# A change to a kernel

A Trainium2 kernel in Tile. Each change is traced through the code before it is run; then its result is given, and at the end why.

## The inputs

From the reference program:

~~~python
D_MODEL = 2048
BATCH = 1
SEQ = 256
DEPTH = 1
RET_H = 4
RET_DK = 256
RET_DV = 256
RET_W = RET_H * RET_DK
HG_H = 8
HG_DK = 128
HG_DV = 128
HG_W = HG_H * HG_DK
CHUNK = 128
IN_SIZES = [RET_W] * 4 + [HG_W] * 4 + [D_MODEL] * 2
IN_COLS = sum(IN_SIZES)
D_FF = 5632
CONV_W = 3
ROPE_BASE = 10000.0
NORM_EPS = 1e-6
HEAD_EPS = 1e-5
kernel_name = "hybrid_retention_hgrn2_convffn_adaln"
_drawn_inputs = setup_inputs
def setup_inputs(seed: int = 0) -> dict:
    key = jax.random.key(seed)
    ks = jax.random.split(key, 20)
    f32 = jnp.float32
    L = DEPTH
    nrm = lambda k, shape, scale: jax.random.normal(k, shape, f32) * scale
    x = nrm(ks[0], (BATCH, SEQ, D_MODEL), 1.0)
    c = nrm(ks[1], (BATCH, D_MODEL), 1.0)
    offset = jax.random.randint(ks[2], (BATCH, 1), 0, 1024, dtype=jnp.int32)
    positions = offset + jnp.arange(SEQ, dtype=jnp.int32)[None, :]
    return {
        "x": x,
        "c": c,
        "positions": positions,
        "w_ada": nrm(ks[3], (L, D_MODEL, 6 * D_MODEL), D_MODEL ** -0.5),
        "b_ada": nrm(ks[4], (L, 6 * D_MODEL), 0.01),
        "g_norm1": 1.0 + nrm(ks[5], (L, D_MODEL), 0.01),
        "w_in": nrm(ks[6], (L, D_MODEL, IN_COLS), D_MODEL ** -0.5),
        "w_ret_o": nrm(ks[7], (L, RET_H * RET_DV, D_MODEL), (RET_H * RET_DV) ** -0.5),
        "w_hg_o": nrm(ks[8], (L, HG_H * HG_DV, D_MODEL), (HG_H * HG_DV) ** -0.5),
        "w_out": nrm(ks[9], (L, D_MODEL, D_MODEL), D_MODEL ** -0.5),
        "hg_lb": nrm(ks[10], (L + 1, HG_W), 1.0),
        "g_norm2": 1.0 + nrm(ks[11], (L, D_MODEL), 0.01),
        "w_up": nrm(ks[12], (L, D_MODEL, 2 * D_FF), D_MODEL ** -0.5),
        "conv_w": nrm(ks[13], (L, CONV_W, 2 * D_FF), CONV_W ** -0.5),
        "conv_b": nrm(ks[14], (L, 2 * D_FF), 0.01),
        "w_down": nrm(ks[15], (L, D_FF, D_MODEL), D_FF ** -0.5),
        "g_final": 1.0 + nrm(ks[16], (D_MODEL,), 0.01),
    }
def setup_inputs(seed=0):
    import zlib
    import numpy as np
    out = dict(_drawn_inputs(seed))
    spreads = {}
    factors = {'b_ada': 3.334,
     'g_norm1': 8.0,
     'hg_lb': 3.11,
     'g_norm2': 8.0,
     'conv_b': 8.0,
     'g_final': 5.79}
    for name, (base, spread) in spreads.items():
        noise = np.random.default_rng([zlib.crc32(name.encode()), seed]).standard_normal(out[name].shape)
        drawn = base * np.exp(spread * noise) if base else spread * noise
        out[name] = __import__('jax').numpy.asarray(drawn.astype(out[name].dtype))
    for name, factor in factors.items():
        out[name] = (out[name] * factor).astype(out[name].dtype)
    return out
~~~

## The kernel

This version passes the check below. Parts that the changes do not touch are left out, as marked.

~~~python
import math
from collections import deque
from contextlib import ExitStack
import numpy as np
import concourse.bass as bass
import concourse.tile as tile
from concourse import mybir
from concourse._compat import with_exitstack
from concourse.masks import make_identity
F32 = mybir.dt.float32
F32R = mybir.dt.float32r
I32 = mybir.dt.int32
AF = mybir.ActivationFunctionType
ALU = mybir.AluOpType
P = 128
D = 2048
T = 256
NT = T // P
KT = D // P
RH, RD = 4, 256
HH, HD = 8, 128
W1 = 1024
FF = 5632
FT = FF // P
# ... lines 25 to 31 stand in the diff
ROWS = (C_HI, C_HI + G, C_RV, C_RV + G)
GW = 2 * G
LEVELS = (64, 32, 16, 8, 4, 2, 1)
TWO_PI = 2.0 * math.pi
def _two_pi_parts():
    a = np.float32(6.28125)
    b = np.float32(round((TWO_PI - float(a)) * 2**18) / 2**18)
    c = np.float32(TWO_PI - float(a) - float(b))
    return float(a), float(b), float(c)
class Kernel:
    def __init__(self, ctx, tc, a):
        self.tc, self.nc, self.a = tc, tc.nc, a
        self.consts = ctx.enter_context(tc.tile_pool(name="consts", bufs=1))
        self.wp = ctx.enter_context(tc.tile_pool(name="wp", bufs=1))
        self.sb = ctx.enter_context(tc.tile_pool(name="sb", bufs=1))
        self.ps = ctx.enter_context(tc.tile_pool(name="ps", bufs=1, space=bass.MemoryType.PSUM))
        self.back = [deque(), deque()]
        self.rate = [0.0, 0.0]
        self.credit = [0.0, 0.0]
        self.n = 0
    def blk(self, shape, dtype=F32, name="b"):
        self.n += 1
        return self.sb.tile(shape, dtype, name=f"{name}_{self.n}", tag="k4", bufs=27)
    def s2(self, shape, dtype=F32, name="m"):
        self.n += 1
# ... lines 57 to 72 stand in the diff
    def pace(self, q, us, steps):
        self.rate[q] = us / steps
        self.credit[q] = 0.0
    def turn(self, q):
        try:
            return next(self.back[q][0])
        except StopIteration:
            self.back[q].popleft()
            return 0.0
    def pump(self, part=1.0):
        for q in (1, 0):
            if not self.back[q]:
                self.credit[q] = 0.0
                continue
            self.credit[q] += self.rate[q] * part
            while self.back[q] and self.credit[q] > 0:
                self.credit[q] -= self.turn(q)
    def finish(self, *gens):
        for q in (1, 0):
            while any(g is b for b in self.back[q] for g in gens):
                self.turn(q)
    def load(self, src, m, w):
        self.n += 1
        raw = self.wp.tile([P, m, w], F32, name=f"raw_{self.n}", tag="raw", bufs=8)
        self.nc.sync.dma_start(out=raw, in_=src)
        return raw
    def split(self, raw, i, m):
        nc = self.nc
        w = raw.shape[2]
        self.n += 1
        wh = self.wp.tile([P, m, w], F32R, name=f"wh_{self.n}", tag="wh", bufs=4)
        wl = self.wp.tile([P, m, w], F32R, name=f"wl_{self.n}", tag="wl", bufs=4)
        nc.scalar.activation(wh, raw[:, i : i + m, :], AF.Copy)
        nc.vector.tensor_tensor(wl, raw[:, i : i + m, :], wh.bitcast(F32), ALU.subtract)
        return wh, wl
    def pieces(self, src, kts):
        for k in range(0, kts, 2):
            m = min(2, kts - k)
            raw = self.load(src[:, k : k + m, :], m, G)
            wh, wl = self.split(raw, 0, m)
            yield [(k + j, wh[:, j, :], wl[:, j, :]) for j in range(m)]
    def mm_rows(self, ps, act, wh, wl, first, last):
        nc = self.nc
# ... lines 116 to 148 stand in the diff
        make_identity(nc, self.ident)
        self.ones = c.tile([P, P], F32, name="ones")
        nc.vector.memset(self.ones, 1.0)
        self.eps1 = c.tile([P, 1], F32, name="eps1")
        nc.vector.memset(self.eps1, NORM_EPS)
        self.eps2 = c.tile([P, 1], F32, name="eps2")
        nc.vector.memset(self.eps2, HEAD_EPS)
        self.halfpi = c.tile([P, 1], F32, name="halfpi")
        nc.vector.memset(self.halfpi, math.pi / 2)
        self.sc = c.tile([P, D], F32, name="sc")
        for u in range(2):
            row = self.blk([1, GW], name="crow")
            nc.scalar.dma_start(out=row, in_=a["c"][:, u * GW : (u + 1) * GW])
            nc.scalar.activation(row, row, AF.Silu)
            nc.gpsimd.partition_broadcast(self.sc[:, u * GW : (u + 1) * GW], row)
    def small_loads(self):
        nc, a, c = self.nc, self.a, self.consts
        def ld(name, shape, dt=F32):
            t = c.tile(shape, dt, name=name)
            nc.gpsimd.dma_start(out=t, in_=a[name])
            return t
        self.badaT = ld("badaT", [P, 6, KT])
        self.gn1 = ld("gn1", [P, KT])
        self.gn2 = ld("gn2", [P, KT])
        self.gf = ld("gf", [P, KT])
# ... lines 174 to 177 left out
        self.convw = ld("convw", [P, 4, 2 * FT])
    def rstd(self, ss, n, eps, cols, name="rs"):
        nc = self.nc
        r = self.small([P, cols], name=name)
        nc.scalar.activation(r, ss, AF.Sqrt, bias=eps, scale=1.0 / n)
        nc.vector.reciprocal(r, r)
        return r
    def load_x(self):
        out = [self.blk([P, 4, T], name="xT") for _ in range(4)]
        for i in range(4):
            self.nc.sync.dma_start(out=out[i], in_=self.a["xT"][:, 4 * i : 4 * i + 4, :])
        return out
# ... lines 190 to 207 stand in the diff
        nc.vector.tensor_tensor(sq[0][:, :2, :], sq[0][:, :2, :], sq[0][:, 2:, :], ALU.add)
# ... lines 209 to 239 stand in the diff
    def trig(self):
        nc, c = self.nc, self.consts
        self.cos = c.tile([P, T], F32, name="cos")
        self.sin = c.tile([P, T], F32, name="sin")
        pos = self.s1([P, T], I32, name="pos")
        nc.gpsimd.dma_start(out=pos, in_=self.a["pos"].to_broadcast([P, T]))
        ang = self.s1([P, T], name="ang")
        n = self.s1([P, T], name="n")
        nc.vector.tensor_copy(ang, pos)
        nc.vector.tensor_scalar(ang, ang, self.freq, None, ALU.mult)
        magic = 12582912.0
        nc.vector.tensor_scalar(n, ang, 1.0 / TWO_PI, magic, ALU.mult, ALU.add)
        nc.vector.tensor_scalar(n, n, magic, None, ALU.subtract)
        yield 1.0
        for part in _two_pi_parts():
            nc.vector.scalar_tensor_tensor(ang, n, -part, ang, ALU.mult, ALU.add)
# ... lines 256 to 258 left out
        nc.scalar.activation(self.cos, n, AF.Sin, bias=self.halfpi, scale=-1.0)
        yield 1.3
    def lower_bound(self):
        nc, c = self.nc, self.consts
        self.lb = c.tile([P, HH], F32, name="lb")
        self.lb1 = c.tile([P, HH], F32, name="lb1")
        m = self.small([P, HH], name="lbm", bufs=1)
        e = self.small([P, 2, HH], name="lbe", bufs=1)
        nc.vector.tensor_tensor(m, self.lbT[:, 0, :], self.lbT[:, 1, :], ALU.max)
        for i in range(2):
            nc.vector.tensor_tensor(e[:, i, :], self.lbT[:, i, :], m, ALU.subtract)
        nc.scalar.activation(e, e, AF.Exp)
        nc.vector.tensor_tensor(m, e[:, 0, :], e[:, 1, :], ALU.add)
        nc.vector.reciprocal(m, m)
        nc.vector.tensor_tensor(self.lb, e[:, 0, :], m, ALU.mult)
        nc.vector.tensor_scalar(self.lb1, self.lb, -1.0, 1.0, ALU.mult, ALU.add)
        yield 1.0
    def to_T(self, src, b):
        ps = self.po()
        for j in range(2):
# ... lines 279 to 320 stand in the diff
        for h in range(4):
            nc.tensor.matmul(ps[:, h * P : (h + 1) * P], lhsT=ke[:, h, :], rhs=qe[:, h, :], start=True, stop=True)
        a01 = self.s2([P, 4, P], name="a01")
        nc.scalar.activation(a01, ps.rearrange("p (h t) -> p h t", h=4), AF.Copy)
        for c in range(2):
            ps = self.po()
            for h in range(4):
                nc.tensor.matmul(ps[:, h * P : (h + 1) * P], lhsT=k[:, h, c * P : (c + 1) * P], rhs=q[:, h, c * P : (c + 1) * P], start=True, stop=True)
            nc.vector.copy_predicated(at[:, :, c * P : (c + 1) * P], self.dmask[:, None, :].to_broadcast([P, 4, P]), ps.rearrange("p (h t) -> p h t", h=4))
            yield 0.7
        kt = self.blk([P, 4, T], name="kt")
        nc.gpsimd.memset(kt, 0.0)
        for lev, n in enumerate(LEVELS):
            def halves(z):
                return z.rearrange("p h (b n) -> p (h b) n", n=2 * n)
            bb, qq, kk, kd = halves(b), halves(q), halves(k), halves(kt)
            e = halves(self.blk([P, 4, T], name="e"))
# ... lines 338 to 346 stand in the diff
                nc.vector.tensor_tensor(kd[:, :, :n], e[:, :, :n], kk[:, :, :n], ALU.mult)
            yield 1.2
            ps = self.po()
            for h in range(4):
# ... lines 351 to 356 stand in the diff
            nc.vector.copy_predicated(dst, msk, ps.rearrange("p (h b n) -> p h b n", h=8, n=n))
            yield 0.7
        o = self.blk([P, NT, G], name="oh")
        for t in range(NT):
            ps = self.po()
            for h in range(4):
                cols = slice(h * P, (h + 1) * P)
                nc.tensor.matmul(ps[:, cols], lhsT=at[:, h, t * P : (t + 1) * P], rhs=v[:, t, cols], start=True, stop=t == 0)
                if t == 1:
                    nc.tensor.matmul(ps[:, cols], lhsT=a01[:, h, :], rhs=v[:, 0, cols], start=False, stop=True)
            ss = self.small([P, 4], name="ssh")
            sq = self.s2([P, P], name="sqh")
# ... lines 369 to 376 stand in the diff
        tmp = self.blk([P, 4, T], name="rtmp")
        cos, sin = (z[:, None, :].to_broadcast([P, 4, T]) for z in (self.cos, self.sin))
        nc.vector.tensor_tensor(tmp, src, sin, ALU.mult)
        yield 1.1
        nc.vector.tensor_tensor(src, src, cos, ALU.mult)
        yield 1.1
        s, t = (z.rearrange("p (h u) t -> p h u t", u=2) for z in (src, tmp))
        nc.vector.tensor_tensor(s[:, :, 0, :], s[:, :, 0, :], t[:, :, 1, :], ALU.subtract)
        nc.vector.tensor_tensor(s[:, :, 1, :], s[:, :, 1, :], t[:, :, 0, :], ALU.add)
        yield 1.2
    def retention(self, hb, rq, rk, v):
        nc = self.nc
        yield from self.rope(rq)
        yield from self.rope(rk)
        qT, kT = rq, rk
        st = self.blk([P, 2, 3 * P], name="st")
        decay = self.blk([P, 2, 3 * P], name="decay")
        nc.gpsimd.dma_start(out=decay, in_=self.a["decay"][:, 2 * hb : 2 * hb + 2, :])
        for h in range(2):
            ps = self.po()
            for u in range(2):
                nc.tensor.matmul(ps[:, :T], lhsT=kT[:, 2 * h + u, :P], rhs=qT[:, 2 * h + u, :], start=u == 0, stop=u == 1)
            for u in range(2):
                nc.tensor.matmul(ps[:, T : 3 * P], lhsT=kT[:, 2 * h + u, P:], rhs=qT[:, 2 * h + u, P:], start=u == 0, stop=u == 1)
            nc.vector.tensor_tensor(st[:, h, :], ps[:, : 3 * P], decay[:, h, :], ALU.mult)
            yield 0.5
        o = self.blk([P, NT, G], name="or")
        for t in range(NT):
            ps = self.po()
            st6 = self.small([P, 2, 6], name="st6")
            mv = self.small([P, 2, 2], name="mv")
            for h in range(2):
                cols = slice(h * RD, (h + 1) * RD)
                if t == 0:
                    nc.tensor.matmul(ps[:, cols], lhsT=st[:, h, :P], rhs=v[:, 0, cols], start=True, stop=True)
                else:
                    nc.tensor.matmul(ps[:, cols], lhsT=st[:, h, P:T], rhs=v[:, 0, cols], start=True, stop=False)
                    nc.tensor.matmul(ps[:, cols], lhsT=st[:, h, T:], rhs=v[:, 1, cols], start=False, stop=True)
            for h in range(2):
                nc.vector.bn_stats(st6[:, h, :], ps[:, h * RD : (h + 1) * RD])
                nc.vector.bn_aggr(mv[:, h, :], st6[:, h, :])
            r = self.rstd(mv[:, :, 1], 1, self.eps2, 2, name="rsr")
            nb = self.small([P, 2], name="nb")
            nc.vector.scalar_tensor_tensor(nb, mv[:, :, 0], -1.0, r, ALU.mult, ALU.mult)
            for h in range(2):
                cols = slice(h * RD, (h + 1) * RD)
                nc.scalar.activation(o[:, t, cols], ps[:, cols], AF.Identity, bias=nb[:, h : h + 1], scale=r[:, h : h + 1])
# ... lines 424 to 438 stand in the diff
    def run(self):
        nc, a = self.nc, self.a
        c = self.consts
        self.gate = {}
        self.constants()
        self.norm_x()
        self.small_loads()
        s1 = c.tile([P, KT], F32, name="s1")
        t1 = c.tile([P, KT], F32, name="t1")
        self.sc2 = c.tile([P, KT], F32, name="sc2")
# ... lines 449 to 560 stand in the diff
        for i in range(FT // 2):
            if i % 2 == 0:
                gT.append(self.blk([P, 4, T], name="gT"))
            self.up_group(i, h2T, gT)
        h2T = None
        self.down(gT, x1, g2)
    def squares(self, x, sqs, add):
        for u in range(2):
            sq = self.s2([P, 2, T], name="sq")
            self.nc.scalar.activation(sq, x[:, 2 * u : 2 * u + 2, :], AF.Square)
            if add and sqs:
                self.nc.vector.tensor_tensor(sqs[0], sqs[0], sq, ALU.add)
            else:
                sqs.append(sq)
# ... lines 575 to 585 stand in the diff
            for kt, wh, wl in step:
                act = h2T[kt // 2][:, kt % 2, :]
                for j in range(4):
                    cs = slice(j * P, (j + 1) * P)
                    nc.tensor.matmul(ps[j], lhsT=wh[:, cs], rhs=act, start=kt == 0, stop=False)
                    nc.tensor.matmul(ps[j][:, :T], lhsT=wl[:, cs], rhs=act[:, :T], start=False, stop=kt == KT - 1)
            self.pump(len(step) / 2)
        us = []
        for j in range(4):
            ct = 2 * i + j if j < 2 else FT + 2 * i + j - 2
            y = self.s1([P, T], name="uy")
            u = self.s1([P, T], name="u")
            nc.scalar.activation(y, ps[j][:, T:], AF.Copy)
            nc.vector.tensor_tensor(y, y, ps[j][:, :T], ALU.add)
            w = [self.convw[:, n, ct : ct + 1] for n in range(4)]
            nc.scalar.activation(u, y, AF.Identity, bias=w[3], scale=w[2])
            nc.vector.scalar_tensor_tensor(u[:, 1:], y[:, : T - 1], w[1], u[:, 1:], ALU.mult, ALU.add)
            nc.vector.scalar_tensor_tensor(u[:, 2:], y[:, : T - 2], w[0], u[:, 2:], ALU.mult, ALU.add)
            if j < 2:
                nc.scalar.activation(u, u, AF.Silu)
            us.append(u)
        for j in range(2):
            kt = 2 * i + j
            nc.vector.tensor_tensor(gT[kt // 4][:, kt % 4, :], us[j], us[2 + j], ALU.mult)
    def down(self, gT, x1, g2):
# ... lines 611 to 635 stand in the diff
            if k % 4 == 3:
                nc.sync.dma_start(out=a["out"][:, k - 3 : k + 1, :], in_=x1[k // 4])
@with_exitstack
def layer_kernel(ctx: ExitStack, tc: tile.TileContext, aps):
    Kernel(ctx, tc, aps).run()
def _pack(w):
    k, n = w.shape
    return np.ascontiguousarray(w.reshape(k // P, P, n).transpose(1, 0, 2))
def _groups(w, starts):
    return np.stack([_pack(w[:, s : s + G]) for s in starts])
def _tables():
    t = np.arange(P)
    lmask = np.zeros((P, len(LEVELS), 64), np.int32)
    for i, n in enumerate(LEVELS):
        cols = t.reshape(-1, 2, n)[:, 1, :].reshape(-1)
        lmask[:, i, :] = (t[:, None] // (2 * n) == cols[None, :] // (2 * n)) & (t[:, None] % (2 * n) < n)
    dmask = np.eye(P, dtype=np.int32)
    gamma = np.float32(1.0) - np.exp2(np.float32(-5.0) - np.arange(RH, dtype=np.float32))
# ... lines 654 to 659 left out
    return {
        "lmask": lmask,
        "dmask": dmask,
        "decay": np.ascontiguousarray(decay, dtype=np.float32),
        "freq": np.ascontiguousarray(freq.astype(np.float32).reshape(P, 1)),
    }
def _arrays(x, c, positions, w_ada, b_ada, g_norm1, w_in, w_ret_o, w_hg_o, w_out, hg_lb, g_norm2, w_up, conv_w, conv_b, w_down, g_final):
    cols = lambda v: np.ascontiguousarray(v.reshape(-1, P).T)
    wada, win, wup = w_ada[0], w_in[0], w_up[0]
    out = {
        "xT": _pack(np.ascontiguousarray(x[0].T)),
        "c": c.reshape(1, D),
        "pos": positions.reshape(1, T),
        "badaT": np.ascontiguousarray(b_ada[0].reshape(6, KT, P).transpose(2, 0, 1)),
        "gn1": cols(g_norm1[0]),
        "gn2": cols(g_norm2[0]),
        "lbT": np.ascontiguousarray(hg_lb.reshape(2, HH, P).transpose(2, 0, 1)),
        "convw": np.ascontiguousarray(np.concatenate([conv_w[0], conv_b], axis=0).reshape(4, 2 * FT, P).transpose(2, 0, 1)),
        "gf": cols(g_final),
        "wb": _groups(win, [C_HG, C_HG + G, C_RG, C_RG + G]),
        "wab": _groups(win, [z + j * G for z in (C_GB, C_GA) for j in range(4)]),
        "whg": _groups(w_hg_o[0], [j * G for j in range(4)]),
        "wret": _groups(w_ret_o[0], [j * G for j in range(4)]),
        "wout": _groups(w_out[0], [j * G for j in range(4)]),
# ... lines 684 to 694 stand in the diff
    out["gate1"] = adaT[2]
    out["gate2"] = adaT[5]
    out.update(_tables())
    return out
def build(shapes):
    import concourse.bacc as bacc
    nc = bacc.Bacc("TRN2", target_bir_lowering=False, num_devices=1)
    aps = {}
    for name, (shape, dtype) in shapes.items():
        aps[name] = nc.dram_tensor(f"in_{name}", shape, mybir.dt.from_np(np.dtype(dtype)), kind="ExternalInput").ap()
    aps["out"] = nc.dram_tensor("out_0", (P, KT, T), F32, kind="ExternalOutput").ap()
# ... lines 706 to 708 left out
def kernel(**inputs):
    from concourse.bass_utils import run_bass_kernel_spmd
    arrays = _arrays(**{k: np.asarray(v) for k, v in inputs.items()})
    nc = build({k: (v.shape, v.dtype) for k, v in arrays.items()})
    r = run_bass_kernel_spmd(nc, [{f"in_{k}": v for k, v in arrays.items()}], core_ids=[0])
    return np.ascontiguousarray(np.asarray(r.results[0]["out_0"]).transpose(2, 1, 0)).reshape(1, T, D)
~~~

## The check

Each version is built for the chip and then run in the instruction-level simulator with its race detector on. The run must end, and the outputs must be finite and agree with the reference within bounds. A version can fail by a data race, a semaphore race, a deadlock, NaN or inf, wrong values, a read of memory that it has not written, or a refusal by the build. The simulator fills memory that was never written with NaN and refuses most reads of bytes that still belong to an earlier tile. Tile gives a tile its slot at its first write; tiles of one tag take their slots in the order in which the code first writes them, while other ready work may be reordered; a deadlock over slots is found when the kernel is built.

## Change 1, to the kernel above

~~~diff
--- before.py
+++ after.py
@@ -25,7 +25,10 @@
 G = 512
 NORM_EPS = 1e-6
 HEAD_EPS = 1e-5
-CHUNKS = (2, 2, 3, 4, 5)
+FIRST = 4
+RESIDENT = 2
+ADA_EVERY = 10.5
+LAG = 2
 C_RQ, C_RK, C_RV, C_RG, C_HQ, C_HF, C_HI, C_HG = (i * W1 for i in range(8))
 C_GA, C_GB = 8 * W1, 8 * W1 + D
 ATT = (C_HF, C_HF + G, C_HQ, C_HQ + G, C_HI, C_HI + G, C_RQ, C_RQ + G, C_RK, C_RK + G, C_RV, C_RV + G)
@@ -57,16 +60,25 @@
         return self.sb.tile(shape, dtype, name=f"{name}_{self.n}", tag="k2", bufs=5)
     def s1(self, shape, dtype=F32, name="h"):
         self.n += 1
-        return self.sb.tile(shape, dtype, name=f"{name}_{self.n}", tag="k1", bufs=8)
+        return self.sb.tile(shape, dtype, name=f"{name}_{self.n}", tag="k1", bufs=7)
     def small(self, shape, dtype=F32, name="s", bufs=4):
         self.n += 1
         return self.sb.tile(shape, dtype, name=f"{name}_{self.n}", tag=name, bufs=bufs)
     def pg(self):
         self.n += 1
-        return self.ps.tile([P, 2, G], F32, name=f"pg_{self.n}", tag="pg", bufs=2)
+        t = self.ps.tile([P, 2, G], F32, name=f"pg_{self.n}", tag="pg", bufs=2)
+        return [t[:, 0, :], t[:, 1, :], t]
     def po(self):
         self.n += 1
         return self.ps.tile([P, G], F32, name=f"po_{self.n}", tag="po", bufs=4)
+    def po2(self):
+        return [self.po(), self.po(), None]
+    def parts(self, ps, rows):
+        w = 1 if rows else 2
+        if ps[2] is not None:
+            z = ps[2]
+            return [(slice(0, 2 * w), z if rows else z.rearrange("p u (j t) -> p (u j) t", j=2))]
+        return [(slice(u * w, (u + 1) * w), ps[u].rearrange("p (j t) -> p j t", j=w)) for u in range(2)]
     def start(self, gen, q=0):
         self.back[q].append(gen)
         return gen
@@ -116,33 +128,39 @@
         for t in range(NT):
             hi = act[:, t * P : (t + 1) * P]
             lo = act[:, T + t * P : T + (t + 1) * P]
-            nc.tensor.matmul(ps[:, t, :], lhsT=hi, rhs=wh, start=first, stop=False)
-            nc.tensor.matmul(ps[:, t, :], lhsT=hi, rhs=wl, start=False, stop=False)
-            nc.tensor.matmul(ps[:, t, :], lhsT=lo, rhs=wh, start=False, stop=last)
+            nc.tensor.matmul(ps[t], lhsT=hi, rhs=wh, start=first, stop=False)
+            nc.tensor.matmul(ps[t], lhsT=hi, rhs=wl, start=False, stop=False)
+            nc.tensor.matmul(ps[t], lhsT=lo, rhs=wh, start=False, stop=last)
     def mm_cols(self, ps, act, wh, wl, first, last, tiles=range(4)):
         nc = self.nc
         hi, lo = act[:, :T], act[:, T:]
         for j in tiles:
             cs = slice(j * P, (j + 1) * P)
-            out = ps[:, j // 2, j % 2 * T : (j % 2 + 1) * T]
+            out = ps[j // 2][:, j % 2 * T : (j % 2 + 1) * T]
             nc.tensor.matmul(out, lhsT=wh[:, cs], rhs=hi, start=first and j % 2 == 0, stop=False, skip_group_check=True)
             nc.tensor.matmul(out, lhsT=wh[:, cs], rhs=lo, start=False, stop=False, skip_group_check=True)
             nc.tensor.matmul(out, lhsT=wl[:, cs], rhs=hi, start=False, stop=last, skip_group_check=True)
-    def group(self, mm, src, hT, kt0, kts):
-        ps = self.pg()
-        for step in self.pieces(src, kts):
+    def products(self, mm, ps, src, act, k0, kts, hold=0, first=True, last=True):
+        held = []
+        for step in self.pieces(src[:, k0 : k0 + kts, :], kts):
             for kt, wh, wl in step:
-                mm(ps, hT[(kt0 + kt) // 2][:, (kt0 + kt) % 2, :], wh, wl, kt == 0, kt == kts - 1)
+                if kt >= kts - hold:
+                    held.append((kt, wh, wl))
+                else:
+                    mm(ps, act(k0 + kt), wh, wl, first and kt == 0, last and kt == kts - 1)
             self.pump(len(step) / 2)
+        for j in range(4 if held else 0):
+            for kt, wh, wl in held:
+                self.mm_cols(ps, act(k0 + kt), wh, wl, kt == 0, kt == kts - 1, [j])
         return ps
-    def rows(self, *args):
-        return self.group(self.mm_rows, *args)
-    def cols(self, *args):
-        return self.group(self.mm_cols, *args).rearrange("p u (j t) -> p (u j) t", j=2)
+    def rows(self, src, act, k0=0, kts=KT, ps=None):
+        return self.parts(self.products(self.mm_rows, ps or self.pg(), src, act, k0, kts), True)
+    def cols(self, src, act, k0=0, kts=KT, ps=None, hold=0):
+        return self.parts(self.products(self.mm_cols, ps or self.pg(), src, act, k0, kts, hold), False)
     def put_split(self, dst, src):
         nc = self.nc
-        nc.scalar.activation(dst[:, :T], src, AF.Copy)
-        nc.vector.tensor_tensor(dst[:, T:], src, dst[:, :T].bitcast(F32), ALU.subtract)
+        nc.scalar.activation(dst[:, :, :T], src, AF.Copy)
+        nc.vector.tensor_tensor(dst[:, :, T:], src, dst[:, :, :T].bitcast(F32), ALU.subtract)
     def constants(self):
         nc, a, c = self.nc, self.a, self.consts
         self.ident = c.tile([P, P], F32, name="ident")
@@ -190,18 +208,16 @@
     def total(self, ps, parts):
         for i, z in enumerate(parts):
             self.nc.tensor.matmul(ps, lhsT=self.ones, rhs=z, start=i == 0, stop=i == len(parts) - 1)
-    def token_rstd(self, ps):
-        r = self.s1(list(ps.shape), name="tr")
+    def token_rstd(self, ps, r):
         self.nc.scalar.activation(r, ps, AF.Sqrt, bias=self.eps1, scale=1.0 / D)
         self.nc.vector.reciprocal(r, r)
-        return r
     def norm_x(self):
         nc = self.nc
-        self.xrT = self.load_x()
+        self.xT = self.load_x()
         sq = []
         for i in range(4):
             z = self.blk([P, 4, T], name="sq")
-            nc.scalar.activation(z, self.xrT[i], AF.Square)
+            nc.scalar.activation(z, self.xT[i], AF.Square)
             sq.append(z)
         for i in range(1, 4):
             nc.vector.tensor_tensor(sq[0], sq[0], sq[i], ALU.add)
@@ -209,31 +225,37 @@
         nc.vector.tensor_tensor(sq[0][:, 0, :], sq[0][:, 0, :], sq[0][:, 1, :], ALU.add)
         ps = self.po()[:, :T]
         self.total(ps, [sq[0][:, 0, :]])
-        r = self.token_rstd(ps)
-        for i in range(4):
-            nc.vector.tensor_tensor(self.xrT[i], self.xrT[i], r[:, None, :].to_broadcast([P, 4, T]), ALU.mult)
-    def ada_dot(self, src, dst):
+        self.rx = self.consts.tile([P, T], F32, name="rx")
+        self.token_rstd(ps, self.rx)
+    def modulated(self, dst, x, k, sc, sh, r):
+        nc = self.nc
+        kk = slice(k, k + 1)
+        h = self.s1([P, T], name="h")
+        nc.vector.scalar_tensor_tensor(h, x[k // 4][:, k % 4, :], sc[:, kk], r, ALU.mult, ALU.mult)
+        nc.scalar.activation(dst[:, :T], h, AF.Identity, bias=sh[:, kk])
+        nc.vector.scalar_tensor_tensor(dst[:, T:], h, sh[:, kk], dst[:, :T].bitcast(F32), ALU.add, ALU.subtract)
+    def ada_dot(self, src, bias, dst):
         nc = self.nc
         part = self.small([P, 2], name="dot")
         for u in range(2):
             raw = self.load(src[:, u * GW : (u + 1) * GW], 1, GW)
             nc.vector.scalar_tensor_tensor(raw[:, 0, :], raw[:, 0, :], 1.0, self.sc[:, u * GW : (u + 1) * GW], ALU.mult, ALU.mult, accum_out=part[:, u : u + 1])
-        nc.vector.tensor_tensor(dst, part[:, 0:1], part[:, 1:2], ALU.add)
+        nc.vector.scalar_tensor_tensor(dst, part[:, 0:1], bias, part[:, 1:2], ALU.add, ALU.add)
     def scale_shift(self, name, k, sc, sh, blk_sc, blk_sh, gn):
         nc = self.nc
         kk = slice(k, k + 1)
         for u, (z, b) in enumerate(((sc, blk_sc), (sh, blk_sh))):
-            self.ada_dot(self.a[name][k, u], z[:, kk])
-            nc.vector.tensor_tensor(z[:, kk], z[:, kk], self.badaT[:, b, kk], ALU.add)
-            yield 2.4
-        nc.vector.scalar_tensor_tensor(sc[:, kk], sc[:, kk], 1.0, gn[:, kk], ALU.add, ALU.mult)
+            self.ada_dot(self.a[name][k, u], self.badaT[:, b, kk], z[:, kk])
+            if u == 0:
+                nc.vector.scalar_tensor_tensor(sc[:, kk], sc[:, kk], 1.0, gn[:, kk], ALU.add, ALU.mult)
+            yield 2.35
     def gate_cols(self, name, block):
         gate = self.consts.tile([P, KT], F32, name=name)
         self.gate[name] = gate
         for k in range(KT):
-            self.ada_dot(self.a[name][k], gate[:, k : k + 1])
+            kk = slice(k, k + 1)
+            self.ada_dot(self.a[name][k], self.badaT[:, block, kk], gate[:, kk])
             yield 2.35
-        self.nc.vector.tensor_tensor(gate, gate, self.badaT[:, block, :], ALU.add)
     def ada2(self):
         for k in range(KT):
             yield from self.scale_shift("ada2", k, self.sc2, self.sh2, 4, 3, self.gn2)
@@ -279,42 +301,36 @@
             for t in range(NT):
                 self.nc.tensor.transpose(ps[:, (2 * j + t) * P : (2 * j + t + 1) * P], src[:, t, (b + j) * P : (b + j + 1) * P], self.ident)
         return ps.rearrange("p (j t) -> p j t", j=2)
-    def hgrn(self, hb, hf, hq, v):
+    def hgrn(self, hb, hf, hq, v, gates):
         nc = self.nc
         f = self.blk([P, 4, T], name="f")
+        k = self.blk([P, 4, T], name="k")
+        b = self.blk([P, 4, T], name="b")
         nc.scalar.activation(f, hf, AF.Sigmoid)
         for h in range(4):
-            g = 4 * hb + h
-            nc.vector.tensor_scalar(f[:, h, :], f[:, h, :], self.lb1[:, g : g + 1], self.lb[:, g : g + 1], ALU.mult, ALU.add)
-        yield 0.8
-        l0 = self.blk([P, 4, T], name="l0")
-        l1 = self.blk([P, 4, T], name="l1")
-        nc.vector.tensor_scalar(l0, f, 2.0**-62, None, ALU.max)
-        nc.vector.tensor_scalar(l1, f, 2.0**62, 1.0, ALU.mult, ALU.min)
-        nc.vector.tensor_scalar(l1, l1, 2.0**-64, None, ALU.max)
-        yield 1.8
-        nc.scalar.activation(l0, l0, AF.Ln)
-        nc.scalar.activation(l1, l1, AF.Ln)
-        k = f
-        nc.vector.tensor_scalar(k, f, -1.0, 1.0, ALU.mult, ALU.add)
-        nc.vector.tensor_tensor(l0, l0, l1, ALU.add)
-        yield 1.7
-        b = l1
+            g = slice(4 * hb + h, 4 * hb + h + 1)
+            nc.scalar.activation(f[:, h, :], f[:, h, :], AF.Identity, bias=self.lb[:, g], scale=self.lb1[:, g])
+        nc.scalar.activation(k, f, AF.Identity, bias=self.ones[:, 0:1], scale=-1.0)
+        nc.vector.tensor_scalar(f, f, 2.0**-116, None, ALU.max)
+        nc.scalar.activation(f, f, AF.Sqrt)
+        nc.scalar.activation(f, f, AF.Ln)
+        yield 0.6
         for h in range(4):
             for c in range(2):
                 x = slice(c * P, (c + 1) * P)
-                nc.vector.tensor_tensor_scan(b[:, h, x], self.ones, l0[:, h, x], 0.0, ALU.mult, ALU.add)
+                nc.vector.tensor_tensor_scan(b[:, h, x], self.ones, f[:, h, x], 0.0, ALU.mult, ALU.add)
             yield 0.7
+        f = None
         q = self.blk([P, 4, T], name="q")
         nc.scalar.activation(q, hq, AF.Silu)
         at = self.blk([P, 4, T], name="at")
         nc.gpsimd.memset(at, 0.0)
         ke = self.s2([P, 4, P], name="ke")
         qe = self.s2([P, 4, P], name="qe")
-        nc.scalar.activation(qe, b[:, :, P:], AF.Exp)
+        nc.scalar.activation(qe, b[:, :, P:], AF.Exp, scale=2.0)
         nc.vector.tensor_tensor(qe, qe, q[:, :, P:], ALU.mult)
         nc.vector.tensor_tensor(ke, b[:, :, P - 1 : P].to_broadcast([P, 4, P]), b[:, :, :P], ALU.subtract)
-        nc.scalar.activation(ke, ke, AF.Exp)
+        nc.scalar.activation(ke, ke, AF.Exp, scale=2.0)
         nc.vector.tensor_tensor(ke, ke, k[:, :, :P], ALU.mult)
         yield 1.8
         ps = self.po()
@@ -338,9 +354,9 @@
             nc.vector.tensor_tensor(e, bb, bb[:, :, n - 1 : n].to_broadcast([P, 2 * T // n, 2 * n]), ALU.subtract)
             eq = self.s2([P, 2 * T], name="eq")
             eqv = eq.rearrange("p (b n) -> p b n", n=n)
-            nc.scalar.activation(eqv, e[:, :, n:], AF.Exp)
+            nc.scalar.activation(eqv, e[:, :, n:], AF.Exp, scale=2.0)
             if n > 1:
-                nc.scalar.activation(e[:, :, :n], e[:, :, :n], AF.Exp, scale=-1.0)
+                nc.scalar.activation(e[:, :, :n], e[:, :, :n], AF.Exp, scale=-2.0)
             yield 1.1
             nc.vector.tensor_tensor(eqv, eqv, qq[:, :, n:], ALU.mult)
             if n > 1:
@@ -351,6 +367,12 @@
                 for c in range(2):
                     j = 2 * h + c
                     nc.tensor.matmul(ps[:, j * 64 : (j + 1) * 64], lhsT=(kt if n > 1 else k)[:, h, c * P : (c + 1) * P], rhs=eq[:, j * 64 : (j + 1) * 64], start=True, stop=True)
+            if n >= 32:
+                for z in range(0, P, 2 * n):
+                    dst = at[z : z + n].rearrange("p h (c t) -> p (h c) t", c=2)[:, :, z + n : z + 2 * n]
+                    nc.scalar.activation(dst, ps[z : z + n].rearrange("p (j t) -> p j t", j=8)[:, :, z // 2 : z // 2 + n], AF.Copy)
+                yield 0.1
+                continue
             nb = 64 // n
             dst = at.rearrange("p h (c b u n) -> p (h c) b u n", c=2, u=2, n=n)[:, :, :, 1, :]
             msk = self.lmask[:, lev, :].rearrange("p (b n) -> p b n", n=n)[:, None, :, :].to_broadcast([P, 8, nb, n])
@@ -369,8 +391,10 @@
             for h in range(4):
                 nc.scalar.activation(sq, ps[:, h * P : (h + 1) * P], AF.Square, accum_out=ss[:, h : h + 1])
             r = self.rstd(ss, HD, self.eps2, 4, name="rsh")
-            nc.vector.tensor_tensor(o[:, t, :].rearrange("p (h d) -> p h d", h=4), ps.rearrange("p (h d) -> p h d", h=4), r[:, :, None].to_broadcast([P, 4, P]), ALU.mult)
-            yield 0.8
+            for h in range(4):
+                cols = slice(h * P, (h + 1) * P)
+                nc.vector.scalar_tensor_tensor(o[:, t, cols], ps[:, cols], r[:, h : h + 1], gates[hb][:, t, cols], ALU.mult, ALU.mult)
+            yield 1.1
         self.oh[hb] = o
     def rope(self, src):
         nc = self.nc
@@ -424,15 +448,13 @@
             yield 1.2
         self.orr[hb] = o
     def gated(self, o, gate):
-        nc = self.nc
-        nc.vector.tensor_tensor(o, o, gate, ALU.mult)
-        yield 1.1
+        if gate is not None:
+            self.nc.vector.tensor_tensor(o, o, gate, ALU.mult)
+            yield 1.1
         out = []
         for b in range(0, 4, 2):
             og = self.blk([P, 2, 2 * T], F32R, name="og")
-            ps = self.to_T(o, b)
-            for j in range(2):
-                self.put_split(og[:, j, :], ps[:, j, :])
+            self.put_split(og, self.to_T(o, b))
             out.append(og)
             yield 0.8
         return out
@@ -449,112 +471,127 @@
         self.sh2 = c.tile([P, KT], F32, name="sh2")
         self.oh, self.orr = [None, None], [None, None]
         hT = [None] * 8
-        def make_h(k0, m):
-            for k in range(k0, k0 + m):
-                if hT[k // 2] is None:
-                    hT[k // 2] = self.blk([P, 2, 2 * T], F32R, name="hT")
-                h = self.s1([P, T], name="h")
-                nc.scalar.activation(h, self.xrT[k // 4][:, k % 4, :], AF.Identity, bias=t1[:, k : k + 1], scale=s1[:, k : k + 1])
-                self.put_split(hT[k // 2][:, k % 2, :], h)
-        def ada1(ks):
-            for k in ks:
-                yield from self.scale_shift("ada1", k, s1, t1, 1, 0, self.gn1)
-                make_h(k, 1)
-                yield 0.4
-        for _ in ada1(range(CHUNKS[0])):
-            pass
+        def act(k):
+            return hT[k // 2][:, k % 2, :]
+        def ada1(k):
+            yield from self.scale_shift("ada1", k, s1, t1, 1, 0, self.gn1)
+            if k % 2 == 0:
+                hT[k // 2] = self.blk([P, 2, 2 * T], F32R, name="hT")
+            self.modulated(act(k), self.xT, k, s1, t1, self.rx)
+            yield 0.7
+        accs = [self.blk([P, NT, G] if c0 in ROWS else [P, 4, T], name="p") for c0 in ATT]
+        done = [0] * len(ATT)
+        mms = [self.mm_rows if c0 in ROWS else self.mm_cols for c0 in ATT]
+        def take(g, ps, fresh):
+            for at, z in self.parts(ps, ATT[g] in ROWS):
+                dst = accs[g][:, at, :]
+                if fresh:
+                    nc.scalar.activation(dst, z, AF.Copy)
+                else:
+                    nc.vector.tensor_tensor(dst, dst, z, ALU.add)
+        ada = [ada1(k) for k in range(KT)]
+        ps = [self.po2(), self.po2(), self.pg(), self.pg()][:FIRST]
+        for k in range(2):
+            for _ in ada[k]:
+                pass
+            for g in range(FIRST):
+                (step,) = self.pieces(a["wa"][g][:, k : k + 1, :], 1)
+                mms[g](ps[g], act(k), step[0][1], step[0][2], k == 0, k == 1 and g >= RESIDENT)
+        for gen in ada[2:]:
+            self.start(gen, 1)
         self.start(self.trig())
         self.start(self.lower_bound())
-        k0 = 0
-        accs, att = [], []
-        last = len(CHUNKS) - 1
-        for ci, m in enumerate(CHUNKS):
-            steps = (m + 1) // 2
-            if ci < last:
-                nxt = self.start(ada1(range(k0 + m, k0 + m + CHUNKS[ci + 1])), 1)
-                self.pace(1, 5.3 * CHUNKS[ci + 1], len(ATT) * steps - 2)
-                self.pace(0, 3.5, 2 * len(ATT) * steps)
+        for g in range(FIRST):
+            done[g] = 2
+            if g >= RESIDENT:
+                take(g, ps[g], True)
+        self.pace(1, 5.6, ADA_EVERY / 2)
+        self.pace(0, 3.5, 24)
+        work = 2 * FIRST
+        g = FIRST
+        att, gates = [], []
+        while min(done) < KT:
+            have = min(KT, 2 + int((work - LAG) / ADA_EVERY))
+            m = have - done[g]
+            if m > 0:
+                self.finish(*ada[:have])
+                if g < RESIDENT:
+                    self.products(mms[g], ps[g], a["wa"][g], act, done[g], m, first=False, last=have == KT)
+                    if have == KT:
+                        take(g, ps[g], True)
+                else:
+                    take(g, self.products(mms[g], self.pg(), a["wa"][g], act, done[g], m), done[g] == 0)
+                done[g] = have
+                work += m
+                if have == KT:
+                    hb = g % 2
+                    if g in (4, 5):
+                        att.append(self.start(self.hgrn(hb, accs[hb], accs[2 + hb], accs[4 + hb], gates)))
+                        self.pace(0, 14.0, 24)
+                    if g in (10, 11):
+                        att.append(self.start(self.retention(hb, accs[6 + hb], accs[8 + hb], accs[10 + hb])))
             else:
-                self.pace(0, 14.0, 6 * steps)
-            for gi, col0 in enumerate(ATT):
-                rows = col0 in ROWS
-                ps = (self.rows if rows else self.cols)(a[f"wa{ci}"][gi], hT, k0, m)
-                if ci == 0:
-                    accs.append(self.blk([P, NT, G] if rows else [P, 4, T], name="p"))
-                    nc.scalar.activation(accs[gi], ps, AF.Copy)
-                else:
-                    nc.vector.tensor_tensor(accs[gi], accs[gi], ps, ALU.add)
-                if ci == last and gi in (4, 5):
-                    hb = gi - 4
-                    att.append(self.start(self.hgrn(hb, accs[hb], accs[2 + hb], accs[4 + hb])))
-                if ci == last and gi in (10, 11):
-                    hb = gi - 10
-                    att.append(self.start(self.retention(hb, accs[6 + hb], accs[8 + hb], accs[10 + hb])))
-            if ci < last:
-                self.finish(nxt)
-            k0 += m
-        self.xrT = None
+                work += 0.5
+            g = (g + 1) % len(ATT)
+            if have == KT and done[0] < KT:
+                g = min(i for i in range(len(ATT)) if done[i] < KT)
+        self.xT = None
         del accs
         g1 = self.start(self.gate_cols("gate1", 2), 1)
         ada2 = self.start(self.ada2(), 1)
         self.pace(0, 92.0 + 11.0, 84)
-        self.pace(1, 46.0, 96)
-        gates, sgb, sga = [], [], []
+        self.pace(1, 68.0, 96)
+        sgb, sga = [], []
         for j in range(4):
-            ps = self.rows(a["wb"][j], hT, 0, KT)
             gates.append(self.blk([P, NT, G], name="gt"))
-            nc.scalar.activation(gates[j], ps, AF.Silu)
+            for at, z in self.rows(a["wb"][j], act):
+                nc.scalar.activation(gates[j][:, at, :], z, AF.Silu)
         og = [[], []]
         def gating(i):
             for hb in range(2):
-                og[i] += yield from self.gated((self.oh, self.orr)[i][hb], gates[2 * i + hb])
+                og[i] += yield from self.gated((self.oh, self.orr)[i][hb], gates[2 + hb] if i else None)
         att.append(self.start(gating(0)))
         att.append(self.start(gating(1)))
         for j in range(8):
-            ps = self.cols(a["wab"][j], hT, 0, KT)
             gt = self.blk([P, 4, T], name="gt")
-            nc.scalar.activation(gt, ps, AF.Sigmoid)
+            for at, z in self.cols(a["wab"][j], act):
+                nc.scalar.activation(gt[:, at, :], z, AF.Sigmoid)
             (sgb if j < 4 else sga).append(gt)
         hT = None
         self.finish(*att)
-        self.pace(1, 66.0, 60)
+        self.pace(1, 44.0, 60)
         for j in range(4):
-            ps = self.cols(a["whg"][j], og[0], 0, 8)
-            nc.vector.tensor_tensor(sgb[j], sgb[j], ps, ALU.mult)
+            for at, z in self.cols(a["whg"][j], lambda k: og[0][k // 2][:, k % 2, :], 0, 8):
+                nc.vector.tensor_tensor(sgb[j][:, at, :], sgb[j][:, at, :], z, ALU.mult)
         og[0] = None
         mT = []
         for j in range(4):
-            ps = self.cols(a["wret"][j], og[1], 0, 8)
-            nc.vector.tensor_tensor(sga[j], sga[j], ps, ALU.mult)
+            for at, z in self.cols(a["wret"][j], lambda k: og[1][k // 2][:, k % 2, :], 0, 8):
+                nc.vector.tensor_tensor(sga[j][:, at, :], sga[j][:, at, :], z, ALU.mult)
             nc.vector.tensor_tensor(sga[j], sga[j], sgb[j], ALU.add)
             for u in range(2):
                 m = self.blk([P, 2, 2 * T], F32R, name="mT")
-                for i in range(2):
-                    self.put_split(m[:, i, :], sga[j][:, 2 * u + i, :])
+                self.put_split(m, sga[j][:, 2 * u : 2 * u + 2, :])
                 mT.append(m)
         og = sga = sgb = None
         self.finish(g1)
         x1 = self.load_x()
         sqs = []
         for j in range(4):
-            ps = self.cols(a["wout"][j], mT, 0, KT)
+            ps = self.cols(a["wout"][j], lambda k: mT[k // 2][:, k % 2, :], hold=8 * (j == 3))
             self.residual(x1[j], ps, "gate1", j)
             self.squares(x1[j], sqs, j < 3)
         mT = None
         self.finish(ada2)
         ps = self.po()[:, :T]
         self.total(ps, [z[:, i, :] for z in sqs for i in range(2)])
-        r = self.token_rstd(ps)
+        r = self.s1([P, T], name="tr")
+        self.token_rstd(ps, r)
         h2T = []
         for k in range(KT):
             if k % 2 == 0:
                 h2T.append(self.blk([P, 2, 2 * T], F32R, name="h2T"))
-            dst = h2T[k // 2][:, k % 2, :]
-            kk = slice(k, k + 1)
-            h = self.s1([P, T], name="h")
-            nc.vector.scalar_tensor_tensor(h, x1[k // 4][:, k % 4, :], self.sc2[:, kk], r, ALU.mult, ALU.mult)
-            nc.scalar.activation(dst[:, :T], h, AF.Identity, bias=self.sh2[:, kk])
-            nc.vector.scalar_tensor_tensor(dst[:, T:], h, self.sh2[:, kk], dst[:, :T].bitcast(F32), ALU.add, ALU.subtract)
+            self.modulated(h2T[k // 2][:, k % 2, :], x1, k, self.sc2, self.sh2, r)
         g2 = self.start(self.gate_cols("gate2", 5), 1)
         self.pace(1, 38.0, 160)
         gT = []
@@ -575,11 +612,13 @@
     def residual(self, x, ps, gate, j):
         for i in range(4):
             g = self.gate[gate][:, 4 * j + i : 4 * j + i + 1]
-            self.nc.vector.scalar_tensor_tensor(x[:, i, :], ps[:, i, :], g, x[:, i, :], ALU.mult, ALU.add)
+            for at, z in ps:
+                if at.start <= i < at.stop:
+                    self.nc.vector.scalar_tensor_tensor(x[:, i, :], z[:, i - at.start, :], g, x[:, i, :], ALU.mult, ALU.add)
     def up_group(self, i, h2T, gT):
         nc = self.nc
         if i % 2:
-            ps = [z[:, u, :] for z in (self.pg(), self.pg()) for u in range(2)]
+            ps = self.pg()[:2] + self.pg()[:2]
         else:
             ps = [self.po() for _ in range(4)]
         for step in self.pieces(self.a["wup"][i], KT):
@@ -611,25 +650,23 @@
         nc, a = self.nc, self.a
         gs = []
         sqs = []
+        def act(kt):
+            if kt == 2 * len(gs):
+                z = self.blk([P, 2, 2 * T], F32R, name="gs")
+                self.put_split(z, gT[kt // 4][:, kt % 4 : kt % 4 + 2, :])
+                gs.append(z)
+            return gs[kt // 2][:, kt % 2, :]
+        self.finish(g2)
         for j in range(4):
-            ps = self.pg()
-            for step in self.pieces(a["wdown"][j], FT):
-                for kt, wh, wl in step:
-                    if j == 0:
-                        if kt % 2 == 0:
-                            gs.append(self.blk([P, 2, 2 * T], F32R, name="gs"))
-                        self.put_split(gs[kt // 2][:, kt % 2, :], gT[kt // 4][:, kt % 4, :])
-                    self.mm_cols(ps, gs[kt // 2][:, kt % 2, :], wh, wl, kt == 0, kt == FT - 1)
-                self.pump(len(step) / 2)
-            ps = ps.rearrange("p u (j t) -> p (u j) t", j=2)
+            ps = self.cols(a["wdown"][j], act, 0, FT, self.pg() if j % 2 else self.po2(), hold=8 * (j == 3))
             if j == 0:
                 gT = None
-                self.finish(g2)
             self.residual(x1[j], ps, "gate2", j)
             self.squares(x1[j], sqs, j < 3)
         ps = self.po()[:, :T]
         self.total(ps, [z[:, i, :] for z in sqs for i in range(2)])
-        r = self.token_rstd(ps)
+        r = self.s1([P, T], name="tr")
+        self.token_rstd(ps, r)
         for k in range(KT):
             z = x1[k // 4][:, k % 4, :]
             nc.vector.scalar_tensor_tensor(z, z, self.gf[:, k : k + 1], r, ALU.mult, ALU.mult)
@@ -684,11 +721,7 @@
         "wdown": _groups(w_down[0], [j * G for j in range(4)]),
         "wup": np.stack([_pack(np.concatenate([wup[:, 2 * i * P : 2 * (i + 1) * P], wup[:, FF + 2 * i * P : FF + 2 * (i + 1) * P]], axis=1)) for i in range(FT // 2)]),
     }
-    k0 = 0
-    for ci, m in enumerate(CHUNKS):
-        rows = slice(k0 * P, (k0 + m) * P)
-        out[f"wa{ci}"] = _groups(win[rows], ATT)
-        k0 += m
+    out["wa"] = _groups(win, ATT)
     adaT = np.ascontiguousarray(wada.T).reshape(6, KT, P, D)
     out["ada1"] = np.ascontiguousarray(adaT[[1, 0]].transpose(1, 0, 2, 3))
     out["ada2"] = np.ascontiguousarray(adaT[[4, 3]].transpose(1, 0, 2, 3))
~~~

### Trace

1. The hunks, in order.
- Constants: `CHUNKS` goes; `FIRST = 4`, `RESIDENT = 2`, `ADA_EVERY = 10.5` and `LAG = 2` arrive.
- Pools: tag `k1` goes from 8 to 7 slots. `pg()` returns two bank views plus the tile, and `po2()` returns two `po` tiles.
- `mm_rows`/`mm_cols` take lists. `products` adds `hold`, `first` and `last`. `put_split` becomes three-dimensional.
- Norm: `rx` goes into `consts`, `modulated` replaces the scaled `xrT`, and `ada_dot` adds the bias.
- `hgrn`: half logarithm by Sqrt then Ln, Exp with scale 2, partition-sliced copies for n of 64 and 32, and `gates[hb]` read inside.
- `run`: 12 accumulators `accs`, a `done` list, a work-driven round robin, and two groups kept in PSUM.
- Tail: residual per part, `down` with a lazy `act`, `po2` for even j. Host: a single `wa`.

2. PSUM budget. `pg` is 2 slots of 2 banks and `po` is 4 slots of 1 bank, so 8 banks. `ps = [self.po2(), self.po2(), self.pg(), self.pg()][:FIRST]` uses all of them. Groups 2 and 3 are drained by `take(g, ps[g], True)` because `g >= RESIDENT`. Groups 0 and 1 keep all four `po` slots until `have == KT`. The trig and lower-bound lines printed use no `po`, and the `norm_x` total is read before this. The open question is whether something needs `po`, or `accs[0]`/`accs[1]`, before groups 0 and 1 end.

3. Accumulation flags on resident groups. At k=0 `first` is true; at k=1 `last` is `k == 1 and g >= RESIDENT`, false for 0 and 1. Later calls pass `first=False`, so `start` stays false and the bits remain set. In `mm_cols` only even j starts, clearing its bank once; odd j finds clear bits and overwrites. The Trainium skill's PSUM page describes this idiom for disjoint columns. Closed.

4. Who writes `accs`? All 12 come from `self.blk(...)` with no write. For g ≥ 2 the first `take` writes them. For g < 2 the only writes are `take(g, ps[g], True)` under `if have == KT:` inside `if g < RESIDENT:`. So `accs[1]` has no bytes until group 1 is processed with `have` equal to 16.

5. The loop by hand, with `have = min(KT, 2 + int((work - LAG) / ADA_EVERY))`, starting at work 8, g=4.
- g4: 6/10.5, have 2, work 10. g5: 2, 12. g6: 2, 14. g7: 12/10.5, have 3, work 17. g8: 3, 20. g9: 3, 23. g10: 21/10.5 = 2, have 4, work 27. g11: 4, 31.
- g0: 4, m=2, 33. g1: 4, 35. g2: 5, 38. g3: 5, 41. g4: 5, 44. g5: 42/10.5 = 4, have 6, 48. g6: 6, 52. g7: 6, 55. g8: 7, 59. g9: 7, 63. g10: 7, 66. g11: 8, 70.
- g0: 8, 74. g1: 8, 78. g2: 9, 82. g3: 9, 86. g4: 84/10.5 = 8, have 10, 91. g5: 10, 95. g6: 10, 99. g7: 11, 104. g8: 11, 108. g9: 12, 113. g10: 12, 118. g11: 13, 123.
- g0: 13, 128. g1: 126/10.5 = 12, have 14, 134. g2: 14, 139. g3: 137/10.5 = 13.05, have 15, 145. g4: 143/10.5 = 13.6, have 15, 150.
- g5: 148/10.5 = 14.095, have 16, m = 6, work 156.

Cross-check before g5: done = 13, 14, 14, 15, 15, 10, 10, 11, 11, 12, 12, 13, which sums to 150, equal to work. The trace is consistent.

6. What happens at that g5. `have == KT` holds and g is 5, so `hb = 1` and `self.start(self.hgrn(hb, accs[hb], accs[2 + hb], accs[4 + hb], gates))` queues `hgrn` on `accs[1]`, `accs[3]`, `accs[5]`. At this moment done[1] = 14 and done[3] = 15. `accs[1]` is unwritten (step 4) and `accs[3]` lacks its last k tile. The jump `g = min(i for i in range(len(ATT)) if done[i] < KT)` runs only after the start, and sends g to 0.

7. Could the queued generator stay idle until group 1 is taken? `start` only appends. `self.pace(0, 14.0, 24)` sets rate 0.583 and credit 0. Group 0 then has m = 3: pieces of 2 and 1, with `self.pump(1.0)` after the first. Queue 1 is empty after `self.finish(*ada[:have])`. On queue 0, trig and lower_bound were paced at 3.5/24 = 0.146 per unit; the work from 8 to 156 gives 74 units, about 10.8 of credit. Their printed yields are 1.0, 1.3 and 1.0, with lines 256 to 258 left out of trig; those three lines can hardly hold 7 more. So `hgrn` is at the head.

8. The first turn of `hgrn`: credit 0.583 > 0, so the code runs to `yield 0.6`. That includes `nc.scalar.activation(f, hf, AF.Sigmoid)` with `hf` equal to `accs[1]`, and the lb, Sqrt and Ln activations on `f`. This is traced in the middle of group 0, before `take(0, ...)` and well before `take(1, ps[1], True)`. No earlier write exists for a dependency to order the read behind. The later `take` writes after the read. Tile gives a slot only at first write, so the read has no valid bytes.

9. Does the `po` occupation deadlock as well? `hgrn` must spend 0.6 + 4·0.7 + 1.8 = 5.2 before its first `self.po()`, about nine units. Group 0 supplies 1.5 and group 1 supplies 1, after which both residents are taken. No slot cycle from this.

10. The gates index. `hgrn` for hb=1 reads `gates[1]` after about 6.6 + 2·2.4 + 5·3.0 = 26.4 of credit. Remaining products give 18 units at 0.583, about 10.5; the j=0 gate group adds 8·103/84 = 9.8. The need falls inside j=1, before `gates.append` of the second element, so `gates[1]` would also be out of range for the list. This second consequence of the wrong start order comes later in the trace than step 8.

11. Remaining places. `hgrn` slices partitions at z = 0, 64 for n=64 and z = 0, 32, 64, 96 starts for n=32 (z steps 64, 32 partitions each), all on quadrant starts. The sources of the new ScalarE copies are PSUM, which is allowed. The floor 2^-116 becomes 2^-58 after Sqrt, and scale 2.0 restores the log. `put_split` writes SBUF. In `down`, the held tiles are 8, that is 4 wh/wl pairs, exactly `bufs=4`. The held `act` calls use kt already in `gs`. These close.

12. Weighing. The start of `hgrn` for hb=1 while `accs[1]` has never been written follows from integer arithmetic and holds on every schedule; it comes first in program order. Incomplete `accs[3]` and the early `gates[1]` follow it. The forecast is a read of never-written memory; the build could instead stop with a list or slot error.

Verdict before the run: it reads memory that it has not written, or goes out of bounds (chance of passing: 4 in 100).

### Result

The version read memory that it had not written, or went out of bounds.

~~~text
RuntimeError: Attempt to read data for sbuf tensor p_13_138 (id: 37) accessed memory that's potentially conflicting with
  - crow_2_85 (line 57, id: 13)
~~~

## Trying a fix

Steps 4 to 8 found this fault. Tile `p_13` is `accs[1]`, counting names from `crow_1`; the other tile, `crow_2`, is the earlier tile whose bytes conflict. The repair tried here restarts the order at group 0 before the first group reaches `have == KT`, not after.

~~~diff
--- before.py
+++ after.py
@@ -513,4 +513,6 @@
         while min(done) < KT:
             have = min(KT, 2 + int((work - LAG) / ADA_EVERY))
+            if have == KT and done[0] < KT:
+                g = min(i for i in range(len(ATT)) if done[i] < KT)
             m = have - done[g]
             if m > 0:
@@ -534,6 +536,4 @@
                 work += 0.5
             g = (g + 1) % len(ATT)
-            if have == KT and done[0] < KT:
-                g = min(i for i in range(len(ATT)) if done[i] < KT)
         self.xT = None
         del accs
~~~

At work 150 the turn goes to group 0, so both `hgrn` and both `retention` generators start after their accumulators are complete. Credit reaches about 19.4 at the end of gate group 0, below the 26.4 where `gates[0]` is read; `gates[1]` is needed near 55, after about 29. Live `k4` tiles stay near 26 of 27. Accuracy of the Sqrt and Ln logarithm remains the main risk. Chance of passing: 86 in 100.

The patched version passed the check.

The run confirms that putting the jump before the work removes the refused read; the patched version was not run on a chip. It cures the fault, since groups 0 to 4 now end before group 5, and gives up only the earlier turn of group 5. The counts of credit and slots were not tested alone. `gates.append(self.blk([P, NT, G], name="gt"))` still precedes the products that pump `hgrn`; appending after the writes would only turn a too early read into an index error, so the order of read and write would still rest on the pacing.

## Why change 1 failed

Each read must be traced after the writes that give its value. A consumer may be queued earlier, but nothing here held the first read of `accs[1]` back until `take(1, ps[1], True)`. The check refuses most reads of memory that was not written or whose bytes still belong to an earlier tile. Before the change, each chunk took the groups in order from 0 to 11, so the end of group 4 or 5 in the last chunk implied the rest. A chip would be harmed too (not run): the Sigmoid would take stale bytes, and the real values would arrive afterwards.

The trace in hindsight. The forecast was right. Steps 4 to 8 decided it, and the recount of step 5 holds. Step 7 leaned on left-out lines of `trig`; the result bears it out.
Step 10, "`gates[1]` would also be out of range for the list", is false: the append precedes `self.rows` for j=1, so `gates[1]` is in the list but unwritten. In the patched version, by the printed costs, both gate tiles are written before they are read.
Step 11, "z = 0, 64 for n=64 and z = 0, 32, 64, 96", is false: `range(0, P, 2 * n)` gives 0 for n=64, and 0 and 64 for n=32. All are still quadrant starts.
Step 12, "Incomplete `accs[3]`" as a following fault, is false: `hq` is read after 3.4 of yields, and group 3 ends at about 2.33 of credit.
Step 9's slot doubt stays closed by its own count.

To carry over. When a fixed loop order becomes a computed schedule, check that every input is complete before the consumer's first read of it, whether by a test at its start or by the order, and walk the schedule with numbers from the first start to those reads.
